# A change to a kernel

A Trainium2 kernel in raw Bass. Each change is traced through the code before it is run; then its result is given, and at the end why.

## The inputs

From the reference program:

~~~python
D_MODEL = 1024
BATCH = 1
SEQ = 512
DEPTH = 1
ROPE_THETA = 10000.0
NORM_EPS = 1e-6
GN_EPS = 1e-5
RET_HEADS = 4
RET_DK = 64
RET_DV = 128
RET_CHUNK = 128
NSA_HEADS = 8
NSA_KV_HEADS = 2
NSA_DK = 64
NSA_GROUP = NSA_HEADS // NSA_KV_HEADS
CMP_BLOCK = 32
CMP_STRIDE = 16
CMP_HID = 256
SLC_BLOCK = 64
SLC_TOPK = 16
SLC_LOCAL = 2
WINDOW = 512
NSA_QBLOCK = 128
SEL_BIG = 1e9
NEG = -1e30
D_RET = RET_HEADS * RET_DV
D_NSA = NSA_HEADS * NSA_DK
D_MIX = D_RET + D_NSA
RET_QK = RET_HEADS * RET_DK
NSA_KV = NSA_KV_HEADS * NSA_DK
NSA_GATES = 3 * NSA_HEADS
SPLITS = [RET_QK, RET_QK, D_RET, D_RET, D_NSA] + [NSA_KV] * 6 + [NSA_GATES]
IN_COLS = sum(SPLITS)
D_FF = 2816
CONV_WIDTH = 3
DEPTH_2 = 2
N_EVEN = (DEPTH_2 + 1) // 2
N_ODD = DEPTH_2 // 2
A_WIDTH = D_MODEL // 2
A_HEADS = 4
A_HEAD_DIM = A_WIDTH // A_HEADS
MLSTM_CHUNK = 128
CONV_WIDTH_2 = 5
B_WIDTH = D_MODEL - A_WIDTH
B_GROUPS = 4
B_GROUP_DIM = B_WIDTH // B_GROUPS
SGU_CHUNK = 128
C_HEADS = 16
C_NOPE = 64
C_V = 64
def setup_inputs(seed=0):
    out = dict(first_inputs(seed))
    for name, value in second_inputs(seed + 1).items():
        if name != "x":
            out[name + "_2"] = value
    return out
def setup_inputs(seed=0):
    import zlib
    import numpy as np
    out = dict(_drawn_inputs(seed))
    spreads = {}
    factors = {'ret_gn_w': 3.466,
     'cmp_k_pos': 25.682,
     'cmp_v_pos': 4.902,
     'norm_mix_post': 2.976,
     'norm_ffn_pre': 3.06,
     'norm_ffn_post': 4.345,
     'ab_norm_2': 5.133,
     'ab_head_g_2': 64.0,
     'ab_v_g_2': 8.0,
     'ab_bs_2': 8.0,
     'c_norm_2': 8.0,
     'c_q_g_2': 8.0,
     'c_kv_g_2': 22.784,
     'ffn_norm_2': 11.411,
     'final_norm_2': 22.54}
    for name, (base, spread) in spreads.items():
        noise = np.random.default_rng([zlib.crc32(name.encode()), seed]).standard_normal(out[name].shape)
        drawn = base * np.exp(spread * noise) if base else spread * noise
        out[name] = __import__('jax').numpy.asarray(drawn.astype(out[name].dtype))
    for name, factor in factors.items():
        out[name] = (out[name] * factor).astype(out[name].dtype)
    return out
~~~

## The kernel

This version passes the check below. Parts that the changes do not touch are left out, as marked.

~~~python
from contextlib import ExitStack
import numpy as np
import concourse.bass as bass
from concourse import mybir
F32 = mybir.dt.float32
F32R = mybir.dt.float32r
BF16 = mybir.dt.bfloat16
I32 = mybir.dt.int32
ACT = mybir.ActivationFunctionType
ALU = mybir.AluOpType
AX = mybir.AxisListType
P = 128
S = 512
NT = S // P
D = 1024
KD = D // P
PANEL = 1024
NEG = -1e30
HALF_SWAP = [*range(16, 32), *range(16)]
RET_Q, RET_K, RET_V, RET_G = 0, 2, 4, 8
CMP_IN, NSA_Q, NSA_K, NSA_V, NSA_GATE = 12, 14, 18, 20, 24
CMP_W1, CMP_W2, OUT1 = 25, 33, 34
FF0 = 42
FF0_CHUNKS = [8, 8, 6]
AB_GATE = FF0 + sum(2 * c + KD for c in FF0_CHUNKS)
AB_QK = AB_GATE + 1
AB_V, AB_O, AB_VB, AB_U = AB_QK + 8, AB_QK + 12, AB_QK + 16, AB_QK + 20
OUT2 = AB_U + 4
FF1 = OUT2 + KD
FF_CHUNKS = 4
C_IN = FF1 + FF_CHUNKS * 16
MLA_V = C_IN + 6
MLA = MLA_V + 2
HEADS = 16
OUT3 = MLA + HEADS
FF2 = OUT3 + KD
PANELS_USED = FF2 + FF_CHUNKS * 16
PANELS = (PANELS_USED + 2 + 3) // 4 * 4
def columns(*parts):
    at, out = 0, {}
    for name, n in parts:
        out[name] = (at, n)
        at += n
    return out, at
SMALL, SMALL_N = columns(
# ... lines 46 to 49 left out
FIRST, FIRST_N = columns(("rope_c", 512), ("rope_s", 512), ("cmp_c", 32), ("cmp_s", 32), ("decay", 2048))
SECOND, SECOND_N = columns(("sgu_b", 512), ("g_v", 512), ("ws_t", 512))
MASKS, MASKS_N = columns(("ident", 128), ("q_k", 128), ("k_q", 128), ("cmp_q_k", 128), ("cmp_k_q", 512))
def plus(v, i, k):
    return v if i is None else i * k + v
NORM_LIST = (
# ... lines 56 to 60 left out
NORM = {}
for _n, (_name, _k, _d, _e) in enumerate(NORM_LIST):
    NORM[_name] = (_n, sum(q[1] for q in NORM_LIST[:_n]), _k, _d, _e)
SPLIT_NORMS = ("mix_pre", "ffn_pre", "ab", "ffn1", "c", "ckv", "cq", "ffn2")
SPLITS_BEFORE = {}
_at = 0
for _name in SPLIT_NORMS:
    SPLITS_BEFORE[_name] = _at
    _at += NORM[_name][2]
def output_of(panel):
    return panel if panel <= CMP_W1 else panel - 2 if panel <= MLA_V else panel - 2 - 2 - HEADS
def attention_memory(sb, c, tag="a"):
    return dict(
        pr=sb("pr" + tag, [P, 4, S], F32, c), shift=sb("shift" + tag, [4, 2, S], F32R, c),
        negm=sb("negm" + tag, [P, 2, 4], F32, c), mx=sb("mx" + tag, [P, 2, 4], F32, c), w4=sb("w4" + tag, [P, 4], F32, c),
        by_token=sb("by_token" + tag, [P, 2, NT, P], F32, c), term=sb("term" + tag, [P, NT, 64], F32, c))
def build(nc, A):
    with ExitStack() as ctx:
        build_in(nc, A, ctx)
def build_in(nc, A, ctx):
    def sb(name, shape, dt, c=ctx):
        return c.enter_context(nc.sbuf_tensor(name, shape, dt))
    def sem(name):
        return ctx.enter_context(nc.semaphore(name))
    x = sb("x", [P, KD, S], F32)
# ... lines 86 to 96 left out
    ps = ctx.enter_context(nc.psum_tensor("ps", [P, 8, S], F32))
    with ExitStack() as c:
        first = sb("first", [P, FIRST_N], F32, c)
        rq_hi, rq_lo = sb("rq_hi", [P, 2, S], F32R, c), sb("rq_lo", [P, 2, S], F32R, c)
        rk_hi, rk_lo = sb("rk_hi", [P, 2, S], F32R, c), sb("rk_lo", [P, 2, S], F32R, c)
# ... lines 102 to 158 left out
    ones = small[:, SMALL["ones"][0]:SMALL["ones"][0] + P]
    ident = small[:, SMALL["ident"][0]:SMALL["ident"][0] + P]
    def col(name, n=0, k=1):
        return small[:, SMALL[name][0] + n:SMALL[name][0] + n + k]
    def mask(name):
        return masks[:, MASKS[name][0]:MASKS[name][0] + MASKS[name][1]]
    def table(t, where, name):
        return t[:, where[name][0]:where[name][0] + where[name][1]]
    raw_in = [sem(f"raw_in{n}") for n in range(4)]
    consts_in, x_in, first_in, second_in, pos_in = (sem(n) for n in (
        "consts_in", "x_in", "first_in", "second_in", "pos_in"))
    w_hi_ready, w_lo_ready, panel_read, tile_out, ev_used = (sem(n) for n in (
        "w_hi_ready", "w_lo_ready", "panel_read", "tile_out", "ev_used"))
    sq_ready, acc_ready, ss_ready, ms_ready, inv_ready, inv_diag, inv_wide, normed, n_hi, n_lo = (sem(n) for n in (
        "sq_ready", "acc_ready", "ss_ready", "ms_ready", "inv_ready", "inv_diag", "inv_wide", "normed", "n_hi", "n_lo"))
    dve_step, pool_set, x_ready, mix_ready = (sem(n) for n in ("dve_step", "pool_set", "x_ready", "mix_ready"))
    cmp_in_ready, cmp_hid_ready, cmp_ready, v_ready = (sem(n) for n in (
        "cmp_in_ready", "cmp_hid_ready", "cmp_ready", "v_ready"))
    turned, turned_high = sem("turned"), sem("turned_high")
    v_copied, q_proj, q_scaled, q_high, q_low, k_proj, k_high, k_low = (sem(n) for n in (
        "v_copied", "q_proj", "q_scaled", "q_high", "q_low", "k_proj", "k_high", "k_low"))
    ret_s, ret_p, ret_pv, ret_o = (sem(n) for n in ("ret_s", "ret_p", "ret_pv", "ret_o"))
    mx_ready, mx_done, negm_ready, negm_turned, shift_ready, s_ready, exp_done, pv_done = (sem(n) for n in (
        "mx_ready", "mx_done", "negm_ready", "negm_turned", "shift_ready", "s_ready", "exp_done", "pv_done"))
    o_used = sem("o_used")
    conv_done, gelu_done, hid_ready, hid_hi_ready, hid_lo_ready = (sem(n) for n in (
        "conv_done", "gelu_done", "hid_ready", "hid_hi_ready", "hid_lo_ready"))
    gate_raw, gate_abs, gate_exp, gate_ln, scan_sum, scan_floor, floor_exp, a_ready, a_turned, a_col = (sem(n) for n in (
        "gate_raw", "gate_abs", "gate_exp", "gate_ln", "scan_sum", "scan_floor", "floor_exp", "a_ready", "a_turned",
        "a_col"))
    vb_ms, vb_inv, sgu_ready, sgu_read, qk_conv, qk_silu = (sem(n) for n in (
        "vb_ms", "vb_inv", "sgu_ready", "sgu_read", "qk_conv", "qk_silu"))
    row_wide, row_out, ml_s, ml_diag, ml_decay, ml_p, ml_pv, ml_read, ml_o = (sem(n) for n in (
        "row_wide", "row_out", "ml_s", "ml_diag", "ml_decay", "ml_p", "ml_pv", "ml_read", "ml_o"))
    ang_ready, trig_ready = sem("ang_ready"), sem("trig_ready")
    stored = sem("stored")
    units = []
    for t in range(4):
        for half in range(2):
            for s in range(3):
# ... lines 199 to 202 left out
                units.append(dict(q=(nq_hi[r, t, :], nq_lo[r, t, :]), k=k, v=v, half=half, scale=0.125, at=at1, s=s, t=t,
                                  kind="cmp" if s == 0 else "causal", tiles=1 if s == 0 else NT, gate=s * 8 + half * 4 + t,
                                  pair=t, last=half == 1 and s == 2))
    NSA_UNITS = len(units)
    for u in range(HEADS):
# ... lines 208 to 213 left out
    MIX_BEFORE = [4 + p if p < 4 else 16 + p - 4 for p in range(12)]
# ... lines 215 to 226 left out
    X_WRITES = {}
    def down_tile(pe, dense, panel, i, tiles, hidden, c):
        dense(panel, i, moving=(hid_hi, hid_lo), tiles=tiles,
              **({} if hidden is None else dict(ready=hid_lo_ready, base=plus(hidden, c, 8))))
    def down(pe, dense, panel, tiles, hidden):
        for k in range(KD):
            down_tile(pe, dense, panel + k, None, tiles, hidden if k == 0 else None, None)
    block = ctx.enter_context(nc.Block())
    @block.sync
    def _(sp):
        for n in range(4):
            sp.dma_start(raw[:, n, :], A["panels"][n]).then_inc(raw_in[n], 16)
        with sp.Fori(1, PANELS // 4) as i:
            for n in range(4):
                sp.wait_ge(w_lo_ready, i * 4 + (n - 3))
                sp.dma_start(raw[:, n, :], A["panels"][i * 4 + n]).then_inc(raw_in[n], 16)
        first_norm = NORM["final"][1]
        for k in range(KD):
            sp.wait_ge(normed, first_norm + k + 1)
            sp.dma_start(A["out"][k], y[:, k, :]).then_inc(stored, 16)
        sp.wait_ge(stored, 16 * KD)
# ... lines 248 to 257 left out
        def inverse_root(name):
            n = NORM[name][0]
            pool.wait_ge(ms_ready, n + 1)
            nc.gpsimd.tensor_tensor(r4[:, 1, :], r4[:, 0, :], col("minus_half", 0, 4), ALU.pow).then_inc(inv_ready, 1)
# ... lines 262 to 274 left out
    def _(pe):
        def product(out, a, b, start, stop):
            nc.tensor.matmul(out, a[0], b[0], start=start, stop=False)
            nc.tensor.matmul(out, a[0], b[1], start=False, stop=False)
            return nc.tensor.matmul(out, a[1], b[0], start=False, stop=stop)
        def w(panel, a, b):
            return w_hi[:, panel % 2, a:b], w_lo[:, panel % 2, a:b]
        def dense(panel, i=None, moving=(h_hi, h_lo), tiles=KD, ready=None, base=0, most=None):
            o = output_of(panel)
            pe.wait_ge(w_lo_ready, plus(panel + 1, i, 4))
            if o >= 4:
                pe.wait_ge(tile_out, plus(o - 3, i, 4))
            for k in range(tiles):
                if ready is not None:
                    pe.wait_ge(ready, base + k + 1 if most is None else min(base + k + 1, most))
                last = product(ps[:, o % 4, :], w(panel, k * P, (k + 1) * P), (moving[0][:, k, :], moving[1][:, k, :]),
                               k == 0, k == tiles - 1)
            last.then_inc(panel_read, 1)
        def token_major(panel, width):
            o = output_of(panel)
            pe.wait_ge(tile_out, o)
            for c in range(4):
                pe.wait_ge(w_lo_ready, panel + c + 1)
                for kk in range(2):
                    for t in range(NT):
                        kt = 2 * c + kk
                        at = slice(t * P, (t + 1) * P)
                        last = product(ps[:, (o + t) % 4, 0:width], (h_hi[:, kt, at], h_lo[:, kt, at]),
                                       w(panel + c, kk * 512, kk * 512 + width), kt == 0, kt == KD - 1)
                last.then_inc(panel_read, 1)
        def norm(name):
            n, before, tiles, width, _ = NORM[name]
            pe.wait_ge(acc_ready, before + tiles)
            for t in range(NT):
                last = nc.tensor.matmul(ps[:, 6, t:t + 1], tmp[:, 2, t * P:(t + 1) * P], ones[:, 0:1], start=True, stop=True)
            last.then_inc(ss_ready, 1)
            pe.wait_ge(inv_diag, n + 1)
            if before:
                pe.wait_ge(normed, before)
            nc.tensor.matmul(ps[:, 7, :], ones, tmp[:, 3, :], start=True, stop=True).then_inc(inv_wide, 1)
        def maxima(u, tiles=range(NT)):
            n, (q, _), (k, _) = u["n"], u["q"], u["k"]
            if u["kind"] == "cmp":
                if n:
                    pe.wait_ge(mx_done, 4 * n)
                for t in range(NT):
                    out = ps[:, 2, t * 32:(t + 1) * 32]
                    nc.tensor.matmul(out, mask("ident"), mask("cmp_q_k")[:, t * 32:(t + 1) * 32], start=True, stop=False)
                    last = nc.tensor.matmul(out, q[:, t * P:(t + 1) * P], k[:, 0:32], start=False, stop=True)
                last.then_inc(mx_ready, 4)
                return
            for t in tiles:
                keys = (t + 1) * P if u["kind"] == "causal" else S
                out = ps[:, 2 + t % 2, :]
                if 4 * n + t >= 2:
                    pe.wait_ge(mx_done, 4 * n + t - 1)
                last = nc.tensor.matmul(out[:, 0:keys], q[:, t * P:(t + 1) * P], k[:, 0:keys], start=True,
                                        stop=u["kind"] != "causal")
                if u["kind"] == "causal":
                    last = nc.tensor.matmul(out[:, keys - P:keys], mask("ident"), mask("q_k"), start=False, stop=True)
                last.then_inc(mx_ready, 1)
        def turn(u):
            n = u["n"]
            pe.wait_ge(negm_ready, n + 1)
            if n:
                pe.wait_ge(shift_ready, n)
            if n >= 2:
                pe.wait_ge(o_used, n - 1)
            nc.tensor.matmul(ps[0:4, 6 + n % 2, 384:512], u["at"]["negm"][:, n % 2, :], ident, start=True,
                             stop=True).then_inc(negm_turned, 1)
        def scores(u, kt):
            n, m = u["n"], u["first"] + kt
            a = kt * P if u["kind"] == "causal" else 0
            out = ps[:, 4 + m % 2, :]
            pe.wait_ge(shift_ready, n + 1)
            if m >= 2:
                pe.wait_ge(exp_done, m - 1)
            nc.tensor.matmul(out[:, a:S], ones_r[:, :], u["at"]["shift"][:, n % 2, a:S], start=True, stop=False)
            if u["kind"] == "causal":
                nc.tensor.matmul(out[:, a:a + P], mask("ident"), mask("k_q"), start=False, stop=False)
            if u["kind"] == "cmp":
                nc.tensor.matmul(out[:, :], mask("ident"), mask("cmp_k_q"), start=False, stop=False)
            k = (u["k"][0][:, kt * P:(kt + 1) * P], u["k"][1][:, kt * P:(kt + 1) * P])
            product(out[:, a:S], k, (u["q"][0][:, a:S], u["q"][1][:, a:S]), False, True).then_inc(s_ready, 1)
        def values(u, kt):
            n, m = u["n"], u["first"] + kt
            pe.wait_ge(exp_done, m + 1)
            if kt == 0 and n >= 2:
                pe.wait_ge(o_used, n - 1)
            for t in range(kt if u["kind"] == "causal" else 0, NT):
                last = nc.tensor.matmul(ps[:, 6 + n % 2, t * 65:(t + 1) * 65], u["at"]["pr"][:, m % 4, t * P:(t + 1) * P],
                                        u["v"](kt), start=kt == 0 and t == 0, stop=kt == u["tiles"] - 1,
                                        skip_group_check=True)
            last.then_inc(pv_done, 1)
        def turn_pair(u):
            pe.wait_ge(o_used, u["n"] + 1)
            if u["k_mix"] % 8:
                pe.wait_ge(mix_ready, MIX_BEFORE[u["pair"]])
            for t in range(NT):
                last = nc.tensor.transpose(ps[:, 1, t * P:(t + 1) * P], u["at"]["by_token"][:, u["pair"] % 2, t, :], ident)
            last.then_inc(turned, 1)
        pe.wait_ge(consts_in, 32)
        pe.wait_ge(x_in, 16)
# ... lines 378 to 386 left out
        pe.wait_ge(tile_out, o - 3)
        for t in range(NT):
            for k in range(KD):
                at = slice(t * P, (t + 1) * P)
# ... lines 391 to 419 left out
        for h in range(4):
            r = slice(64 * (h % 2), 64 * (h % 2) + 64)
            def ret_values(m, kt):
                pe.wait_ge(ret_p, m + 1)
                nc.tensor.matmul(ps[:, h % 2, kt * P:S], rv[:, kt, h * P:(h + 1) * P], at1["pr"][:, m % 4, kt * P:S],
                                 start=kt == 0, stop=kt == NT - 1).then_inc(ret_pv, 1)
            if h >= 2:
                pe.wait_ge(ret_o, h - 1)
            for kt in range(NT):
                m = 4 * h + kt
                if m >= 2:
                    pe.wait_ge(ret_p, m - 1)
                at = slice(kt * P, (kt + 1) * P)
                product(ps[:, 4 + m % 2, kt * P:S], (rk_hi[r, h // 2, at], rk_lo[r, h // 2, at]),
                        (rq_hi[r, h // 2, kt * P:S], rq_lo[r, h // 2, kt * P:S]), True, True).then_inc(ret_s, 1)
                if kt:
                    ret_values(m - 1, kt - 1)
# ... lines 437 to 441 left out
        pe.wait_ge(cmp_ready, 3)
        nsa = units[:NSA_UNITS]
        pe.wait_ge(mix_ready, 4)
        maxima(nsa[0])
        maxima(nsa[1])
        turn(nsa[0])
        for n, u in enumerate(nsa):
            ahead = nsa[n + 2] if n + 2 < NSA_UNITS else None
            apart = ahead is not None and ahead["kind"] != "cmp"
            scores(u, 0)
            if u["tiles"] > 1:
                scores(u, 1)
            if ahead is not None:
                maxima(ahead, range(0, 1))
            values(u, 0)
            if apart:
                maxima(ahead, range(1, 2))
            if n + 1 < NSA_UNITS:
                turn(nsa[n + 1])
            if n and nsa[n - 1]["last"]:
                turn_pair(nsa[n - 1])
            if u["tiles"] > 1:
                scores(u, 2)
                values(u, 1)
            if apart:
                maxima(ahead, range(2, 3))
            if u["tiles"] > 1:
                scores(u, 3)
                values(u, 2)
            if apart:
                maxima(ahead, range(3, 4))
            if u["tiles"] > 1:
                values(u, 3)
        turn_pair(nsa[-1])
        def dense_run(panel, count, **first):
            for j in range(4):
                dense(panel + j, **(first if j == 0 else {}))
            if count > 4:
                with pe.Fori(1, count // 4) as i:
                    for j in range(4):
                        dense(panel + j, i)
        dense_run(OUT1, KD, ready=mix_ready, base=0)
        norm("mix_post")
        norm("ffn_pre")
        panel, hidden = FF0, 0
        for c, tiles in enumerate(FF0_CHUNKS):
# ... lines 488 to 495 left out
        for panel in range(AB_QK, AB_V):
            dense(panel)
        for t in range(NT):
            if t == 0:
                pe.wait_ge(a_ready, 1)
            last = nc.tensor.matmul(ps[:, 6, t * 64:(t + 1) * 64], la[:, t * P:(t + 1) * P], ident[0:64, 0:64],
                                    start=True, stop=True)
        last.then_inc(a_turned, 1)
# ... lines 504 to 518 left out
        def row(n, h, d, src):
            if n:
                pe.wait_ge(row_out, n)
            nc.tensor.matmul(ps[:, 7, :], ident[0:64, 32 * d + h:32 * d + h + 1].to_broadcast([64, P]), src[:, :],
                             start=True, stop=True).then_inc(row_wide, 1)
        for h in range(4):
            if h:
# ... lines 526 to 531 left out
            def ml_values(m, kt, d, order):
                pe.wait_ge(ml_p, 8 * h + m + 1)
                a, b = (kt * P, S) if d == 0 else (0, (kt + 1) * P)
                begins, ends = kt == (0 if d == 0 else 3), kt == 2
                wt = weights[:, m % 4, a:b]
                nc.tensor.matmul(ps[:, 2 * d, a:b], av[:, kt, h * P:(h + 1) * P], wt, start=begins, stop=ends)
                nc.tensor.matmul(ps[:, 2 * d + 1, a:b], ones, wt, start=begins, stop=ends).then_inc(ml_pv, 1)
            def ml_scores(n, kt):
                if 4 * h + n >= 2:
                    pe.wait_ge(ml_p, 8 * h + 2 * n - 2)
                at = slice(kt * P, (kt + 1) * P)
                product(ps[:, 4 + n % 2, :], (aq_hi[:, 4 + h, at], aq_lo[:, 4 + h, at]), (aq_hi[:, h, :], aq_lo[:, h, :]),
                        True, True).then_inc(ml_s, 1)
            ml_scores(0, 0)
            ml_scores(1, 3)
# ... lines 547 to 559 left out
        def feed_forward(panel, base, hidden, name):
            norm(name)
            dense_run(panel, 8, ready=n_lo, base=SPLITS_BEFORE[name])
            down(pe, dense, panel + 8, 8, hidden)
            with pe.Fori(0, FF_CHUNKS - 1) as c:
                with pe.Fori(0, 2) as j:
                    for n in range(4):
                        dense(panel + 16 + n, c * 4 + j)
                for k in range(4):
                    down_tile(pe, dense, panel + 24 + k, c * 4, 8, hidden + 8 if k == 0 else None, c)
                for k in range(4):
                    down_tile(pe, dense, panel + 28 + k, c * 4, 8, None, None)
# ... lines 572 to 592 left out
        def project_q(n):
            pe.wait_ge(w_lo_ready, MLA + n + 1)
            if n:
                pe.wait_ge(k_low, n)
            for k in range(3):
                last = product(ps[:, 0, :], w(MLA + n, k * P, (k + 1) * P), (cq_hi[:, k, :], cq_lo[:, k, :]), k == 0, k == 2)
            last.then_inc(q_proj, 1)
        def project_k(n):
            pe.wait_ge(q_scaled, n + 1)
            for k in range(2):
                a = 384 + k * P
                last = product(ps[0:64, 0, :], w(MLA + n, a, a + 64), (cq_hi[:, 3 + k, :], cq_lo[:, 3 + k, :]), k == 0, k == 1)
            last.then_inc(panel_read, 1)
        mla = units[NSA_UNITS:]
        project_q(0)
        project_k(0)
        project_q(1)
        project_k(1)
        pe.wait_ge(k_low, 1)
        maxima(mla[0])
        turn(mla[0])
        for n, u in enumerate(mla):
            more = n + 1 < HEADS
            scores(u, 0)
            scores(u, 1)
            if more:
                pe.wait_ge(k_low, n + 2)
                maxima(mla[n + 1], range(0, 2))
            values(u, 0)
            scores(u, 2)
            if more:
                maxima(mla[n + 1], range(2, 4))
            values(u, 1)
            scores(u, 3)
            if n + 2 < HEADS:
                project_q(n + 2)
            values(u, 2)
            if more:
                turn(mla[n + 1])
            if n and mla[n - 1]["last"]:
                turn_pair(mla[n - 1])
            if n + 2 < HEADS:
                project_k(n + 2)
            values(u, 3)
        turn_pair(mla[-1])
        dense_run(OUT3, KD, ready=mix_ready, base=16)
        feed_forward(FF2, 0, sum(FF0_CHUNKS) + 8 * FF_CHUNKS, "ffn2")
        norm("final")
    @block.scalar
    def _(act):
        def split(panel, i=None):
            act.wait_ge(raw_in[panel % 4], plus(16 * (panel // 4 + 1), i, 16))
            if panel >= 2:
                act.wait_ge(panel_read, plus(panel - 1, i, 4))
            nc.scalar.activation(w_hi[:, panel % 2, :], raw[:, panel % 4, :], ACT.Copy).then_inc(w_hi_ready, 1)
        def out(o, func, read, i=None, cols=S, bias=0.0, n=1):
            act.wait_ge(panel_read, plus(read, i, 4))
            if o >= 4:
                act.wait_ge(ev_used, plus(o - 3, i, 4))
            nc.scalar.activation(ev[:, o % 4, 0:cols], ps[:, o % 4, 0:cols], func, bias=bias).then_inc(tile_out, n)
        def step(panel, func=ACT.Copy, i=None, **more):
            act.wait_ge(panel_read, plus(panel + 1, i, 4))
            split(panel + 2, i)
            out(output_of(panel), func, panel + 1, i, **more)
        def token_major(panel, func, cols):
            for c in range(4):
                split(panel + c + 2)
            for t in range(NT):
                out(output_of(panel) + t, func, panel + 4, cols=cols)
        def step_run(panel, count, func=ACT.Copy):
            with act.Fori(0, count // 4) as i:
                for j in range(4):
                    step(panel + j, func, i)
        def squares(name, ready, value):
            _, before, tiles, _, _ = NORM[name]
            act.wait_ge(ready, value)
            for k in range(tiles):
                m = before + k
                if m >= 2:
                    act.wait_ge(acc_ready, m - 1)
                nc.scalar.activation(tmp[:, m % 2, :], norm_source[name][:, k, :], ACT.Square).then_inc(sq_ready, 1)
        def highs(name):
            _, before, tiles, _, _ = NORM[name]
            for k in range(tiles):
                act.wait_ge(normed, before + k + 1)
                nc.scalar.activation(norm_split[name][0][:, k, :], tmp[:, (before + k) % 2, :], ACT.Copy).then_inc(n_hi, 1)
        act.dma_start(small[:], A["small"]).then_inc(consts_in, 16)
        act.dma_start(masks[:], A["masks"]).then_inc(consts_in, 16)
        act.dma_start(x[:], A["x"].rearrange("k p s -> p k s")).then_inc(x_in, 16)
        act.dma_start(first[:], A["first"]).then_inc(first_in, 16)
        split(0)
        split(1)
# ... lines 685 to 691 left out
        for panel in range(CMP_IN, NSA_V):
            step(panel)
        token_major(NSA_V, ACT.Copy, 256)
        step(NSA_GATE, ACT.Sigmoid, cols=P)
        for kv in range(2):
# ... lines 697 to 701 left out
        split(CMP_W2 + 2)
        out(CMP_W1 + 4, ACT.Copy, CMP_W2 + 1, cols=62)
        out(CMP_W1 + 5, ACT.Copy, CMP_W2 + 1, cols=64)
        out(CMP_W1 + 6, ACT.Copy, CMP_W2 + 1, cols=64)
        for h in range(4):
            act.wait_ge(ret_pv, 4 * (h + 1))
            if h >= 2:
                act.wait_ge(normed, NORM[f"ret{h - 2}"][1] + 1)
            nc.scalar.activation(ret_out[:, h % 2, :], ps[:, h % 2, :], ACT.Copy).then_inc(ret_o, 1)
            squares(f"ret{h}", ret_o, h + 1)
        def weights_of(u, kt):
            m = u["first"] + kt
            a = kt * P if u["kind"] == "causal" else 0
            act.wait_ge(s_ready, m + 1)
            if m >= 4:
                act.wait_ge(pv_done, m - 3)
            nc.scalar.activation(u["at"]["pr"][:, m % 4, a:S], ps[:, 4 + m % 2, a:S], ACT.Exp,
                                 scale=u["scale"]).then_inc(exp_done, 1)
        def pair_high(u):
            act.wait_ge(turned, u["pair"] + 1)
            nc.scalar.activation(h_hi[:, u["k_mix"], :], ps[:, 1, :], ACT.Copy).then_inc(turned_high, 1)
        act.wait_ge(normed, NORM["ret3"][1] + 1)
        nsa = units[:NSA_UNITS]
        for n, u in enumerate(nsa):
            for kt in range(u["tiles"]):
                weights_of(u, kt)
                if kt == 0 and n and nsa[n - 1]["last"]:
                    pair_high(nsa[n - 1])
        pair_high(nsa[-1])
        step_run(OUT1, KD)
        squares("mix_post", ev_used, FF0_O)
        squares("ffn_pre", x_ready, KD)
        highs("ffn_pre")
        def hidden_high(k, slot, ready, value):
            act.wait_ge(ready, value)
            nc.scalar.activation(hid_hi[:, k, :], hid_f[:, slot, :], ACT.Copy).then_inc(hid_hi_ready, 1)
        panel, hidden = FF0, 0
        for tiles in FF0_CHUNKS:
            def pair(j, i=None, skip=False):
                a = panel + 2 * j
                step(a, i=i)
                step(a + 1, i=i)
                act.wait_ge(ev_used, plus(output_of(a) + 1, i, 4))
                if hidden + j or i is not None:
                    act.wait_ge(hid_ready, plus(hidden + j, i, 2))
                nc.scalar.activation(act_t[:], conv_t[:, 0, :], ACT.Gelu_apprx_tanh).then_inc(gelu_done, 1)
                if not skip:
                    hidden_high(plus(j - 1, i, 2), (j - 1) % 2, hid_ready, plus(hidden + j, i, 2))
            pair(0, skip=True)
            pair(1)
            with act.Fori(1, tiles // 2) as i:
# ... lines 753 to 783 left out
        for h in range(4):
            if h:
                act.wait_ge(ml_read, 2 * h)
            for n in range(4):
                act.wait_ge(row_wide, 4 * h + n + 1)
                nc.scalar.activation(rows[:, n, :], ps[:, 7, :], ACT.Copy).then_inc(row_out, 1)
            for n, kt in enumerate((0, 3, 1, 2)):
                for d in range(2):
# ... lines 792 to 803 left out
        def feed_forward(panel, name):
            squares(name, ev_used, output_of(panel))
            highs(name)
            def chunk(c):
                o = output_of(panel)
                def tile(k, i, skip=False):
                    step(panel + k, ACT.Relu, i)
                    if not skip:
                        hidden_high(k - 1, (k - 1) % 2, ev_used, plus(o + k, i, 4))
                i = None if c is None else c * 4
                for k in range(8):
                    tile(k, i, k == 0)
                hidden_high(7, 1, ev_used, plus(o + 8, i, 4))
                for k in range(8):
                    step(panel + 8 + k, ACT.Copy, i)
            with act.Fori(0, FF_CHUNKS) as c:
                chunk(c)
# ... lines 821 to 834 left out
        for j in range(8):
            t, half = j % 4, j // 4
            act.wait_ge(*((v_ready, j + 1) if j < 7 else (panel_read, MLA)))
            nc.scalar.activation(mla_v[:, t, 8 * half:8 * half + 8, 0:64], ps[:, j % 4, :].rearrange("p (h d) -> p h d", h=8),
                                 ACT.Copy).then_inc(v_copied, 1)
        def q_of(n):
            act.wait_ge(q_scaled, n + 1)
            nc.scalar.activation(qf_hi[:, n % 2, :], q_f[:, :], ACT.Copy).then_inc(q_high, 1)
        def k_of(n):
            act.wait_ge(panel_read, MLA + n + 1)
            nc.scalar.activation(kf_hi[0:64, n % 2, :], ps[0:64, 0, :], ACT.Copy).then_inc(k_high, 1)
            split(MLA + n + 2)
        mla = units[NSA_UNITS:]
        split(MLA)
        split(MLA + 1)
        for n in range(2):
            q_of(n)
            k_of(n)
        for n, u in enumerate(mla):
            for kt in range(4):
                weights_of(u, kt)
            if n + 2 < HEADS:
                q_of(n + 2)
            if n and mla[n - 1]["last"]:
                pair_high(mla[n - 1])
            if n + 2 < HEADS:
                k_of(n + 2)
        pair_high(mla[-1])
        step_run(OUT3, KD)
        feed_forward(FF2, "ffn2")
        squares("final", ev_used, output_of(PANELS_USED))
    @block.vector
    def _(dve):
        V = nc.vector
        so_far, loop = {}, {"i": None, "each": {}}
        def signal(ins, s, n=1, wait=True):
            so_far[s] = so_far.get(s, 0) + n
            ins.then_inc(s, n)
            if wait:
                dve.wait_ge(s, plus(so_far[s], loop["i"], loop["each"].get(s, 0)))
        def link(ins):
            signal(ins, dve_step)
        def enter(i, each, first=0):
            for s, k in each.items():
                so_far[s] = so_far.get(s, 0) - k * first
            loop["i"], loop["each"], loop["start"], loop["first"] = i, each, dict(so_far), first
        def leave(turns):
            for s, k in loop["each"].items():
                assert so_far.get(s, 0) - loop["start"].get(s, 0) == k, s
                so_far[s] += k * (turns - 1 + loop["first"])
            loop["i"], loop["each"] = None, {}
        def low(panel, i=None):
            dve.wait_ge(w_hi_ready, plus(panel + 1, i, 4))
            signal(V.tensor_tensor(w_lo[:, panel % 2, :], raw[:, panel % 4, :], w_hi[:, panel % 2, :].bitcast(F32),
                            ALU.subtract), w_lo_ready, wait=False)
        def take(panel, i=None, extra=0):
            low(panel + 2, i)
            o = output_of(panel)
            dve.wait_ge(tile_out, plus(o + 1, i, 4))
            return ev[:, o % 4, :]
        def take_four(panel):
            for c in range(4):
                low(panel + c + 2)
            for t in range(NT):
                dve.wait_ge(tile_out, output_of(panel) + t + 1)
                yield t, ev[:, (output_of(panel) + t) % 4, :]
        def used(ins):
            signal(ins, ev_used)
        def parts(hi, lo, src):
            link(V.tensor_copy(hi, src))
            return V.tensor_tensor(lo, src, hi.bitcast(F32), ALU.subtract)
        def wide(t4, n=P):
            return t4.unsqueeze(2).to_broadcast([t4.shape[0], 4, n])
        def fours(t):
            return t.rearrange("p (a b) -> p a b", a=4)
        def rope(src, dst, c, s, swapped):
            link(V.stream_shuffle(swapped, src, HALF_SWAP))
            link(V.tensor_tensor(swapped, swapped, s, ALU.mult))
            link(V.tensor_tensor(dst, src, c, ALU.mult))
            link(V.tensor_tensor(dst, dst, swapped, ALU.add))
# ... lines 915 to 930 left out
        def scaled(name, k, gain, out=None):
            m = NORM[name][1] + k
            out = tmp[:, m % 2, :] if out is None else out
            signal(V.scalar_tensor_tensor(out, norm_source[name][:, k, :], gain, ps[:, 7, :], ALU.mult, ALU.mult), normed)
# ... lines 935 to 939 left out
            def lower(k):
                dve.wait_ge(n_hi, at + k + 1)
                signal(V.tensor_tensor(lo[:, k, :], tmp[:, (before + k) % 2, :], hi[:, k, :].bitcast(F32), ALU.subtract), n_lo)
# ... lines 943 to 949 left out
        def norm_add(name):
            inverse(name)
            _, before, tiles, _, _ = NORM[name]
            for k in range(tiles):
                scaled(name, k, col(norm_gain[name], k))
                dve.wait_ge(normed, before + k + 1)
                signal(V.tensor_tensor(x[:, k, :], x[:, k, :], tmp[:, (before + k) % 2, :], ALU.add), x_ready)
        def norm_head(name, gain, gate, k):
            inverse(name)
            before = NORM[name][1]
            t = tmp[:, before % 2, :]
            scaled(name, 0, gain)
            dve.wait_ge(normed, before + 1)
            link(V.tensor_tensor(t, t, gate, ALU.mult))
            signal(parts(h_hi[:, k, :], h_lo[:, k, :], t), mix_ready)
        def take_run(panel, n, each):
            with dve.Fori(0, n // 4) as i:
                enter(i, {ev_used: 4, w_lo_ready: 4})
                for j in range(4):
                    each(j, i, take(panel + j, i))
                leave(n // 4)
# ... lines 971 to 977 left out
        def rope_parts(src, hi, lo):
            rope(src, tmp[:, 2, :], c64, s64, tmp[:, 3, :])
            used(parts(hi, lo, tmp[:, 2, :]))
# ... lines 981 to 1054 left out
                signal(V.tensor_tensor(at1["pr"][:, m % 4, kt * P:S], ps[:, 4 + m % 2, kt * P:S],
                                decay[:, 512 * h:512 * h + S - kt * P], ALU.mult), ret_p)
            if h:
                norm_head(f"ret{h - 1}", col("gn", h - 1), rg[:, h - 1, :], h - 1)
        norm_head("ret3", col("gn", 3), rg[:, 3, :], 3)
        def largest(u, tiles=range(NT)):
            n, at = u["n"], u["at"]
            if u["kind"] == "cmp":
                if tiles.start == 0:
                    dve.wait_ge(mx_ready, 4 * n + 4)
                    signal(V.tensor_reduce(at["mx"][:, n % 2, :], ps[:, 2, 0:P].rearrange("p (a b) -> p a b", a=4), AX.X,
                                           ALU.max), mx_done, 4, wait=False)
            else:
                for t in tiles:
                    keys = (t + 1) * P if u["kind"] == "causal" else S
                    dve.wait_ge(mx_ready, 4 * n + t + 1)
                    signal(V.tensor_reduce(at["mx"][:, n % 2, t:t + 1], ps[:, 2 + t % 2, 0:keys], AX.X, ALU.max), mx_done,
                           wait=False)
            if tiles.stop < NT:
                return
            dve.wait_ge(mx_done, 4 * n + 4)
            signal(V.tensor_scalar(at["negm"][:, n % 2, :], at["mx"][:, n % 2, :], -1e20, -1.0, ALU.max, ALU.mult), negm_ready,
                   wait=False)
        def shift_of(u):
            n = u["n"]
            dve.wait_ge(negm_turned, n + 1)
            signal(V.tensor_tensor(fours(u["at"]["shift"][:, n % 2, :]),
                                   ps[0:4, 6 + n % 2, 384:512].unsqueeze(1).to_broadcast([4, 4, P]),
                                   ident[0:4, 0:4].unsqueeze(2).to_broadcast([4, 4, P]), ALU.mult), shift_ready, wait=False)
        def result(u):
            n, at = u["n"], u["at"]
            dve.wait_ge(pv_done, u["first"] + u["tiles"])
            if u["pair"] % 4 >= 2 and u["half"] == 0 and u["s"] == 0:
                dve.wait_ge(turned, u["pair"] - 1)
            by = ps[:, 6 + n % 2, 0:NT * 65].rearrange("p (t d) -> p t d", t=NT)
            w4 = at["w4"][:].unsqueeze(2)
            if u["gate"] is None:
                link(V.reciprocal(w4, by[:, :, 64:65]))
            else:
                link(V.tensor_scalar(w4, by[:, :, 64:65], 1e-30, None, ALU.max))
                link(V.reciprocal(at["w4"][:], at["w4"][:]))
                link(V.tensor_tensor(at["w4"][:], at["w4"][:], gates[:, :, u["gate"]], ALU.mult))
            total = at["by_token"][:, u["pair"] % 2, :, 64 * u["half"]:64 * u["half"] + 64]
            if u["s"] == 0:
                signal(V.tensor_tensor(total, by[:, :, 0:64], wide(at["w4"][:], 64), ALU.mult), o_used)
            else:
                link(V.tensor_tensor(at["term"][:], by[:, :, 0:64], wide(at["w4"][:], 64), ALU.mult))
                signal(V.tensor_tensor(total, total, at["term"][:], ALU.add), o_used)
        def pair_low(u):
            dve.wait_ge(turned_high, u["pair"] + 1)
            k = u["k_mix"]
            signal(V.tensor_tensor(h_lo[:, k, :], ps[:, 1, :], h_hi[:, k, :].bitcast(F32), ALU.subtract), mix_ready, wait=False)
        nsa = units[:NSA_UNITS]
        largest(nsa[0])
        largest(nsa[1])
        shift_of(nsa[0])
        for n, u in enumerate(nsa):
            if n:
                result(nsa[n - 1])
            if n + 2 < NSA_UNITS:
                largest(nsa[n + 2], range(0, 2))
# ... lines 1116 to 1129 left out
        def hidden_low(k, slot, value):
            dve.wait_ge(hid_hi_ready, value)
            signal(V.tensor_tensor(hid_lo[:, k, :], hid_f[:, slot, :], hid_hi[:, k, :].bitcast(F32), ALU.subtract), hid_lo_ready)
        panel, hidden = FF0, 0
        for c, tiles in enumerate(FF0_CHUNKS):
# ... lines 1135 to 1139 left out
                    def tap(n):
                        at = plus(conv0 + (2 * q + side) * 3 + n, i, 12)
                        return small[:, at:at + 1] if i is None else small[:, bass.ds(at, 1)]
# ... lines 1143 to 1159 left out
            def gather(j, i, src):
                k = plus(j, i, 4)
                if c == 0:
                    used(V.tensor_copy(y[:, k, :], src))
                else:
                    used(V.tensor_tensor(y[:, k, :], y[:, k, :], src, ALU.add))
# ... lines 1166 to 1182 left out
        def scan_all(op):
            for n in range(9):
                a, b = n % 2, 1 - n % 2
                V.tensor_tensor(scan[0:32, b, mid], scan[0:32, a, mid], scan[0:32, a, 256 - 2 ** n:768 - 2 ** n], op)
                link(V.tensor_tensor(scan[32:64, b, mid], scan[32:64, a, mid], scan[32:64, a, 256 + 2 ** n:768 + 2 ** n], op))
# ... lines 1188 to 1201 left out
            def tap(k):
                return small[:, conv1 + 5 * n + k:conv1 + 5 * n + k + 1]
            def add_tap(k, a, b):
                return V.scalar_tensor_tensor(t[:, a:b], src[:, a + k - 2:b + k - 2], tap(k), t[:, a:b], ALU.mult, ALU.add)
# ... lines 1206 to 1228 left out
        def gt_u(g):
            return gt[:, g, :] if g < 3 else qk_f[:, 0, :]
# ... lines 1231 to 1268 left out
        def feed_forward(panel, name, hidden):
            norm_split_of(name)
            o = output_of(panel)
            with dve.Fori(0, FF_CHUNKS) as c:
                enter(c, {ev_used: 16, w_lo_ready: 16, hid_lo_ready: 8})
                i = c * 4
                for k in range(8):
                    src = take(panel + k, i)
                    used(V.tensor_tensor(hid_f[:, k % 2, :], src, src, ALU.mult))
                    if k:
                        hidden_low(k - 1, (k - 1) % 2, plus(hidden + k, c, 8))
                hidden_low(7, 1, plus(hidden + 8, c, 8))
                for k in range(8):
                    src = take(panel + 8 + k, i)
                    used(V.tensor_tensor(x[:, k, :], x[:, k, :], src, ALU.add))
                leave(FF_CHUNKS)
        def add_to_x(j, i, src):
            used(V.tensor_tensor(x[:, plus(j, i, 4), :], x[:, plus(j, i, 4), :], src, ALU.add))
# ... lines 1287 to 1293 left out
        TWO_PI, MAGIC = 2 * np.pi, 1.5 * 2.0 ** 23
# ... lines 1295 to 1326 left out
        def q_scale(n):
            dve.wait_ge(q_proj, n + 1)
            if n:
                dve.wait_ge(q_low, n)
            signal(V.tensor_tensor(q_f[:, :], ps[:, 0, :], q_turn[:, :], ALU.mult), q_scaled, wait=False)
        def q_lower(n):
            dve.wait_ge(q_high, n + 1)
            signal(V.tensor_tensor(qf_lo[:, n % 2, :], q_f[:, :], qf_hi[:, n % 2, :].bitcast(F32), ALU.subtract), q_low,
                   wait=False)
        def k_lower(n):
            dve.wait_ge(k_high, n + 1)
            dve.wait_ge(q_low, n + 1)
            signal(V.tensor_tensor(kf_lo[0:64, n % 2, :], ps[0:64, 0, :], kf_hi[0:64, n % 2, :].bitcast(F32), ALU.subtract),
                   k_low, wait=False)
            low(MLA + n + 2)
        mla = units[NSA_UNITS:]
# ... lines 1343 to 1375 left out
def swapped_order():
    return np.concatenate([np.arange(0, 16), np.arange(32, 48), np.arange(16, 32), np.arange(48, 64)])
def by_feature(w, cols):
    cols = np.asarray(cols)
    out = np.zeros((len(cols) // P, P, PANEL), np.float32)
    for n in range(len(cols) // P):
        c = cols[n * P:(n + 1) * P]
        block = np.zeros((w.shape[0], P), np.float32)
        block[:, c >= 0] = w[:, c[c >= 0]]
        kt = w.shape[0] // P
        out[n, :, :kt * P] = block.reshape(kt, P, P).transpose(1, 0, 2).reshape(P, kt * P)
    return out
def by_token(w, width):
    out = np.zeros((4, P, 2, 512), np.float32)
    out[:, :, :, :width] = w.reshape(4, 2, P, width).transpose(0, 2, 1, 3)
    return out.reshape(4, P, PANEL)
# ... lines 1392 to 1416 left out
    def down(w, at, tiles):
        part = w[at * P:(at + tiles) * P]
        return by_feature(part, np.arange(D))
    up, dn = a["ffn_w_up"][0], a["ffn_w_down"][0]
    half, at = up.shape[1] // 2, 0
    for tiles in FF0_CHUNKS:
# ... lines 1423 to 1432 left out
    def feed_forward(n):
        for c in range(FF_CHUNKS):
            out.append(by_feature(a["ffn_w1_2"][n], np.arange(c * 1024, (c + 1) * 1024)))
            out.append(down(a["ffn_w2_2"][n], c * 8, 8))
# ... lines 1437 to 1441 left out
    mla = np.zeros((HEADS, P, PANEL), np.float32)
# ... lines 1443 to 1455 left out
def lay_small(a):
    out = np.zeros((P, SMALL_N), np.float32)
    def put(name, value):
        at, n = SMALL[name]
        out[:, at:at + n] = value
    def columns_of(v):
        return np.asarray(v).reshape(-1, P).T
# ... lines 1463 to 1476 left out
    at = SMALL["gate_b"][0]
# ... lines 1478 to 1480 left out
    put("freq", np.tile(freq, 8)[:, None])
    put("rope_sign", np.tile(np.repeat([-1.0, 1.0], 16), 4)[:, None])
    put("minus_half", -0.5)
    return out
def rope_tables(positions):
    inv = 1.0 / (np.float32(10000.0) ** (np.arange(0, 64, 2, dtype=np.float32) / np.float32(64)))
    ang = (positions.astype(np.float32)[:, None] * inv.astype(np.float32)[None, :]).astype(np.float64)
    p = np.arange(P)
    f = p % 16 + 16 * (p // 32 % 2)
    sign = np.where(p % 32 < 16, -1.0, 1.0)
    return np.cos(ang)[:, f].T, np.sin(ang)[:, f].T * sign[:, None]
def lay_first():
    out = np.zeros((P, FIRST_N), np.float32)
    def put(name, value):
        at = FIRST[name][0]
        out[:, at:at + value.shape[1]] = value
# ... lines 1497 to 1507 left out
def lay_second(a):
    out = np.zeros((P, SECOND_N), np.float32)
    out[:, 0:512] = a["ab_bs_2"][0].reshape(1, 512)
    out[:, 512:1024] = a["ab_v_g_2"][0][None, :]
    out[:, 1024:] = a["ab_ws_2"][0].transpose(2, 0, 1).reshape(P, 512)
    return out
def lay_masks(dtype):
    out = np.zeros((P, MASKS_N), np.float32)
    def put(name, value):
        out[:, MASKS[name][0]:MASKS[name][0] + value.shape[1]] = value
# ... lines 1518 to 1527 left out
def kernel(**inputs):
# ... lines 1529 to 1538 left out
    dram = {name[3:]: nc.dram_tensor(name, v.shape, mybir.dt.from_np(v.dtype), kind="ExternalInput").ap()
            for name, v in arrays.items()}
    dram["out"] = nc.dram_tensor("out_0", (KD, P, S), F32, kind="ExternalOutput").ap()
# ... lines 1542 to 1545 left out
~~~

## The check

Each version is built for the chip and then run in the instruction-level simulator with its race detector on. The run must end, and the outputs must be finite and agree with the reference within bounds. A version can fail by a data race, a semaphore race, a deadlock, NaN or inf, wrong values, a read of memory that it has not written, or a refusal by the build. The simulator fills memory that was never written with NaN and refuses most reads of bytes that still belong to an earlier tile. The race detector takes semaphore waits and drains, with what follows from them, as order. Queue order serves between TensorE's matmuls and transposes, except in the row-tile case below; on another engine it does not order a compute instruction's write after an earlier compute instruction's read, whatever the distance. It also counts as data races, when nothing orders them, two engines on one PSUM bank and 32-partition quadrant, reads included; two matmuls from different row tiles of one tiling mode into one bank and quadrant; and two Pool instructions in which different Q7 cores both read or both write the same 16 partitions, the cores being counted from each operand's start partition. A wait on an engine's compute instruction covers its earlier compute instructions. Most reads of SBUF or PSUM bytes last written under another tensor's name are refused, padding included.

## Change 1, to the kernel above

~~~diff
--- before.py
+++ after.py
@@ -73,7 +73,7 @@
     return dict(
         pr=sb("pr" + tag, [P, 4, S], F32, c), shift=sb("shift" + tag, [4, 2, S], F32R, c),
         negm=sb("negm" + tag, [P, 2, 4], F32, c), mx=sb("mx" + tag, [P, 2, 4], F32, c), w4=sb("w4" + tag, [P, 4], F32, c),
-        by_token=sb("by_token" + tag, [P, 2, NT, P], F32, c), term=sb("term" + tag, [P, NT, 64], F32, c))
+        osb=sb("osb" + tag, [65, 2, S], F32, c), by_token=sb("by_token" + tag, [P, 2, NT, P], F32, c), term=sb("term" + tag, [P, NT, 64], F32, c))
 def build(nc, A):
     with ExitStack() as ctx:
         build_in(nc, A, ctx)
@@ -180,7 +180,7 @@
     ret_s, ret_p, ret_pv, ret_o = (sem(n) for n in ("ret_s", "ret_p", "ret_pv", "ret_o"))
     mx_ready, mx_done, negm_ready, negm_turned, shift_ready, s_ready, exp_done, pv_done = (sem(n) for n in (
         "mx_ready", "mx_done", "negm_ready", "negm_turned", "shift_ready", "s_ready", "exp_done", "pv_done"))
-    o_used = sem("o_used")
+    o_used, o_out, o_turned = sem("o_used"), sem("o_out"), sem("o_turned")
     conv_done, gelu_done, hid_ready, hid_hi_ready, hid_lo_ready = (sem(n) for n in (
         "conv_done", "gelu_done", "hid_ready", "hid_hi_ready", "hid_lo_ready"))
     gate_raw, gate_abs, gate_exp, gate_ln, scan_sum, scan_floor, floor_exp, a_ready, a_turned, a_col = (sem(n) for n in (
@@ -338,9 +338,9 @@
             pe.wait_ge(negm_ready, n + 1)
             if n:
                 pe.wait_ge(shift_ready, n)
-            if n >= 2:
-                pe.wait_ge(o_used, n - 1)
-            nc.tensor.matmul(ps[0:4, 6 + n % 2, 384:512], u["at"]["negm"][:, n % 2, :], ident, start=True,
+            if n:
+                pe.wait_ge(o_used, n)
+            nc.tensor.matmul(ps[0:4, 7, 384:512], u["at"]["negm"][:, n % 2, :], ident, start=True,
                              stop=True).then_inc(negm_turned, 1)
         def scores(u, kt):
             n, m = u["n"], u["first"] + kt
@@ -358,14 +358,21 @@
             product(out[:, a:S], k, (u["q"][0][:, a:S], u["q"][1][:, a:S]), False, True).then_inc(s_ready, 1)
         def values(u, kt):
             n, m = u["n"], u["first"] + kt
+            a = kt * P if u["kind"] == "causal" else 0
             pe.wait_ge(exp_done, m + 1)
-            if kt == 0 and n >= 2:
-                pe.wait_ge(o_used, n - 1)
-            for t in range(kt if u["kind"] == "causal" else 0, NT):
-                last = nc.tensor.matmul(ps[:, 6 + n % 2, t * 65:(t + 1) * 65], u["at"]["pr"][:, m % 4, t * P:(t + 1) * P],
-                                        u["v"](kt), start=kt == 0 and t == 0, stop=kt == u["tiles"] - 1,
-                                        skip_group_check=True)
-            last.then_inc(pv_done, 1)
+            if kt == 0 and n:
+                pe.wait_ge(o_out, n)
+            nc.tensor.matmul(ps[0:65, 6, a:S], u["v"](kt), u["at"]["pr"][:, m % 4, a:S], start=kt == 0,
+                             stop=kt == u["tiles"] - 1).then_inc(pv_done, 1)
+        def turn_result(u):
+            n = u["n"]
+            pe.wait_ge(o_out, n + 1)
+            if n:
+                pe.wait_ge(o_used, n)
+            for t in range(NT):
+                last = nc.tensor.transpose(ps[:, 7, t * 65:(t + 1) * 65], u["at"]["osb"][:, n % 2, t * P:(t + 1) * P],
+                                           ident[0:65, 0:65])
+            last.then_inc(o_turned, 1)
         def turn_pair(u):
             pe.wait_ge(o_used, u["n"] + 1)
             if u["k_mix"] % 8:
@@ -451,6 +458,8 @@
             scores(u, 0)
             if u["tiles"] > 1:
                 scores(u, 1)
+            if n:
+                turn_result(nsa[n - 1])
             if ahead is not None:
                 maxima(ahead, range(0, 1))
             values(u, 0)
@@ -472,6 +481,7 @@
                 maxima(ahead, range(3, 4))
             if u["tiles"] > 1:
                 values(u, 3)
+        turn_result(nsa[-1])
         turn_pair(nsa[-1])
         def dense_run(panel, count, **first):
             for j in range(4):
@@ -615,6 +625,8 @@
             more = n + 1 < HEADS
             scores(u, 0)
             scores(u, 1)
+            if n:
+                turn_result(mla[n - 1])
             if more:
                 pe.wait_ge(k_low, n + 2)
                 maxima(mla[n + 1], range(0, 2))
@@ -634,6 +646,7 @@
             if n + 2 < HEADS:
                 project_k(n + 2)
             values(u, 3)
+        turn_result(mla[-1])
         turn_pair(mla[-1])
         dense_run(OUT3, KD, ready=mix_ready, base=16)
         feed_forward(FF2, 0, sum(FF0_CHUNKS) + 8 * FF_CHUNKS, "ffn2")
@@ -717,6 +730,12 @@
                 act.wait_ge(pv_done, m - 3)
             nc.scalar.activation(u["at"]["pr"][:, m % 4, a:S], ps[:, 4 + m % 2, a:S], ACT.Exp,
                                  scale=u["scale"]).then_inc(exp_done, 1)
+        def result_of(u):
+            n = u["n"]
+            act.wait_ge(pv_done, u["first"] + u["tiles"])
+            if n >= 2:
+                act.wait_ge(o_turned, n - 1)
+            nc.scalar.activation(u["at"]["osb"][:, n % 2, :], ps[0:65, 6, :], ACT.Copy).then_inc(o_out, 1)
         def pair_high(u):
             act.wait_ge(turned, u["pair"] + 1)
             nc.scalar.activation(h_hi[:, u["k_mix"], :], ps[:, 1, :], ACT.Copy).then_inc(turned_high, 1)
@@ -725,8 +744,11 @@
         for n, u in enumerate(nsa):
             for kt in range(u["tiles"]):
                 weights_of(u, kt)
+                if kt == 0 and n:
+                    result_of(nsa[n - 1])
                 if kt == 0 and n and nsa[n - 1]["last"]:
                     pair_high(nsa[n - 1])
+        result_of(nsa[-1])
         pair_high(nsa[-1])
         step_run(OUT1, KD)
         squares("mix_post", ev_used, FF0_O)
@@ -853,12 +875,15 @@
         for n, u in enumerate(mla):
             for kt in range(4):
                 weights_of(u, kt)
+                if kt == 0 and n:
+                    result_of(mla[n - 1])
             if n + 2 < HEADS:
                 q_of(n + 2)
             if n and mla[n - 1]["last"]:
                 pair_high(mla[n - 1])
             if n + 2 < HEADS:
                 k_of(n + 2)
+        result_of(mla[-1])
         pair_high(mla[-1])
         step_run(OUT3, KD)
         feed_forward(FF2, "ffn2")
@@ -1079,14 +1104,14 @@
             n = u["n"]
             dve.wait_ge(negm_turned, n + 1)
             signal(V.tensor_tensor(fours(u["at"]["shift"][:, n % 2, :]),
-                                   ps[0:4, 6 + n % 2, 384:512].unsqueeze(1).to_broadcast([4, 4, P]),
+                                   ps[0:4, 7, 384:512].unsqueeze(1).to_broadcast([4, 4, P]),
                                    ident[0:4, 0:4].unsqueeze(2).to_broadcast([4, 4, P]), ALU.mult), shift_ready, wait=False)
         def result(u):
             n, at = u["n"], u["at"]
-            dve.wait_ge(pv_done, u["first"] + u["tiles"])
+            dve.wait_ge(o_turned, n + 1)
             if u["pair"] % 4 >= 2 and u["half"] == 0 and u["s"] == 0:
                 dve.wait_ge(turned, u["pair"] - 1)
-            by = ps[:, 6 + n % 2, 0:NT * 65].rearrange("p (t d) -> p t d", t=NT)
+            by = ps[:, 7, 0:NT * 65].rearrange("p (t d) -> p t d", t=NT)
             w4 = at["w4"][:].unsqueeze(2)
             if u["gate"] is None:
                 link(V.reciprocal(w4, by[:, :, 64:65]))
~~~

### Trace

1. The hunks in order.
 - `attention_memory` gains `osb` [65, 2, S] F32, 4096 bytes per partition, for tags at1 and MLA.
 - Semaphores `o_out` and `o_turned` are added beside `o_used`.
 - `turn`: the guard `n >= 2: o_used >= n - 1` becomes `n: o_used >= n`; the output moves from bank `6 + n % 2` to bank 7, columns 384:512, partitions 0:4.
 - `values`: four matmuls [128, 65] into bank `6 + n % 2` become one [65, a:S] into bank 6, guarded by `o_out >= n`.
 - `turn_result` is new: four transposes of `osb[:, n % 2]` into bank 7, columns 0:260, then `o_turned`.
 - PE loops: `turn_result(prev)` after `scores(u, 0)` and `scores(u, 1)`, and once at the end, for both nsa and mla.
 - ACT: `result_of` copies `ps[0:65, 6, :]` into `osb` and increments `o_out`; it is called after `weights_of(u, 0)` of the next unit, and at the end.
 - DVE: `shift_of` reads bank 7; `result` waits `o_turned >= n + 1` and reads bank 7.

2. `osb` and the semaphores. Every row of `osb` that is read, 0:65 by 0:512, is written by `result_of` first: `turn_result` waits `o_out >= n + 1`, and the copy covers 65 partitions and 512 columns. The SBUF total cannot be formed, since the allocations are mostly left out. Growth is 4 KiB per attention memory. Two more semaphores are small beside the 256 on the core, of which some are reserved.

3. Legality of the new `values`. The stationary operand is `u["v"](kt)`, formerly the moving operand with 65 columns, now 128 rows by 65 columns. The moving operand is `pr[:, m % 4, a:S]`, up to 512 columns. The output is [65, S - a] fp32, at most 2048 bytes, which is one bank. Both operands are the same tensors as before with their roles exchanged, so `out = v.T @ pr` has shape [65, tokens], with the denominator in row 64. The first key tile has a = 0 and start=True, so all 512 columns are begun before the narrower causal tiles add to their ranges. The shapes hold.

4. Legality of the transposes. The input is [65, 128] fp32, the identity [65, 65], the output [128, 65] at columns 65t of bank 7. The last ends at column 260, short of column 384 where `turn` writes. For a transpose, clearing the bank's bits is harmless since nothing accumulates there. ACT reads 65 partitions of PSUM and writes SBUF from partition 0, which is legal.

5. Does the first use of bank 7 collide with earlier reads? The norm of `ret3` ends with DVE reading `ps[:, 7, :]` in `scaled`, before `mix_ready` reaches 4. PE does `pe.wait_ge(mix_ready, 4)` before `maxima(nsa[0])` and `turn(nsa[0])`. That wait orders the bank.

6. The PE queue is traced from the start of nsa, with the number in each wait.
 - `turn(nsa[0])`: n = 0, waits `negm_ready >= 1`. DVE's `largest(nsa[0])` supplies it. PE writes bank 7 and `negm_turned` = 1.
 - DVE: `largest(nsa[1])`, then `shift_of(nsa[0])`, so `shift_ready` = 1.
 - Iteration n = 0: the unit is cmp with `tiles=1`. `scores(u, 0)` waits `shift_ready >= 1`, and `s_ready` becomes 1. There is no `scores(u, 1)`. `if n:` is false, so no `turn_result`.
 - `maxima(nsa[2], range(0, 1))`: waits `mx_done >= 7`; units 0 and 1 give 4 + 4 = 8, so it passes.
 - `values(u, 0)`: waits `exp_done >= 1`; ACT's `weights_of(nsa[0], 0)` gives it. `if kt == 0 and n` is false. `pv_done` = 1.
 - `maxima(nsa[2], range(1, 2))`: waits `mx_done >= 8`, which passes.
 - `turn(nsa[1])`: n = 1. It waits `negm_ready >= 2`, given by `largest(nsa[1])`; `shift_ready >= 1`, given; and now `pe.wait_ge(o_used, n)` with n = 1, so `o_used >= 1`.

7. Who can raise `o_used` to 1? In the printed code only `result` increments it, and `o_used` = 1 means `result(nsa[0])` has finished. `result(nsa[0])` begins with `dve.wait_ge(o_turned, n + 1)`, that is `o_turned >= 1`. The only increment of `o_turned` is in `turn_result`, and `turn_result(nsa[0])` stands in PE's iteration n = 1, after `scores(nsa[1], 0)` and `scores(nsa[1], 1)`. PE is still in iteration 0, at a wait in its own stream ahead of that call. PE therefore waits for an increment that depends on a later instruction of its own.

8. Could the cycle be opened by another engine? On ACT, `result_of(nsa[0])` follows `weights_of(nsa[1], 0)`, which waits `s_ready >= m + 1` with m = 1. The second `s_ready` comes from `scores(nsa[1], 0)`, itself behind `turn(nsa[1])` and its `shift_ready >= 2`. So `o_out` also stays at 0 and the circle has a second branch. On DVE the rest of the nsa loop is left out, but no order of those calls can produce `o_turned`, which PE alone makes. TensorE's reorder window only pulls weight loads ahead of matmuls, which does not carry it past a semaphore wait.

9. Was the removed wait different here? The old `turn(nsa[1])` had `if n >= 2`, so it had no `o_used` wait; for n = 2, in iteration 1, it needed `o_used >= 1` from `result(nsa[0])`, which then needed only `pv_done`. The new count asks for one unit more while the result now arrives one stage later.

10. Middle and last trips, were they reached. In iteration n, `turn(nsa[n + 1])` needs `o_used >= n + 1`, which needs `turn_result(nsa[n])` of iteration n + 1. With n = 10 it needs 11 while at most 10 can exist. `turn(mla[n + 1])` stands before `turn_result(mla[n])` in the same way. The fault is in every trip.

11. Remaining places. `values` of unit n + 1 waits `o_out >= n + 1` before overwriting bank 6, so the ACT copy is clear of it. `result_of` waits `o_turned >= n - 1` before it reuses slot `n % 2`, which covers the transposes of unit n - 2. `turn_result` for n waits `o_used >= n`, so the DVE reads of bank 7 for unit n - 1 are over. Between `turn` and `shift_of` in the same bank, `turn_result(nsa[n - 1])` is issued after `scores(u, 0)`, which has waited `shift_ready >= n + 1`. These orders are sound but the program does not reach them.

12. Weighing. No conflict shows before the stop: bank 7 is ordered by `mix_ready`, as is bank 6 after the norm of `ret3`, and in this loop bank 6 gets only unit 0's values. An SBUF refusal for `osb` is possible and cannot be summed. The circular wait at `turn(nsa[1])` is certain on every schedule: PE on `o_used >= 1`, DVE on `o_turned >= 1`, ACT on `s_ready >= 2`. The forecast is a deadlock in the first NSA iteration.

Verdict before the run: it deadlocks (chance of passing: 2 in 100).

### Result

The version deadlocked.

~~~text
DeadlockException: Deadlock detected!
simulate(): machine quiescent with 51 timeline(s) still parked — deadlock:
  core 0 I-11831: parked on SemWait { wait: SyncWait { sync_type: semaphore, id: 149, ant_name: Some("negm_turned"), wait_mode: sem_ge_imm, wait_value: Some(2), wait_reg: None }, receive_overhead_ns: 7 }
  core 0 I-1305: parked on SemWait { wait: SyncWait { sync_type: semaphore, id: 154, ant_name: Some("o_used"), wait_mode: sem_ge_imm, wait_value: Some(1), wait_reg: None }, receive_overhead_ns: 29 }
[cut]
~~~

## Trying a fix

Step 7 found it: the line parked on `o_used` >= 1 is PE in `turn(nsa[1])`, ahead of `turn_result(nsa[0])`. The other line, `negm_turned` >= 2, is DVE in `shift_of(nsa[1])`, waiting for that same turn. Step 10 gives the same fault for `mla`.

~~~diff
--- before.py
+++ after.py
@@ -339,6 +339,6 @@
             if n:
                 pe.wait_ge(shift_ready, n)
-            if n:
-                pe.wait_ge(o_used, n)
+            if n >= 2:
+                pe.wait_ge(o_used, n - 1)
             nc.tensor.matmul(ps[0:4, 7, 384:512], u["at"]["negm"][:, n % 2, :], ident, start=True,
                              stop=True).then_inc(negm_turned, 1)
~~~

In iteration n, `turn` of unit n + 1 now needs `o_used` >= n, fed by `turn_result` of unit n - 1 earlier in that iteration. This covers the last DVE read of bank 7's result; `shift_ready` covers the other. Unit n's transposes come later, behind `shift_ready`. The build reached simulation, so `osb` fits. Left-out DVE order and first MLA use of bank 7 are the remaining risks, both likely sound. Chance of passing: 88 in 100.

The patched version passed the check.

The pass confirms that the guard in `turn` was the fault, and shows no race on bank 7, the risk the forecast left to unprinted DVE lines and the first MLA use; the patched version was not run on a chip. The patch cures the cycle for the NSA and MLA units alike, since both call the same `turn`. It keeps `osb`, the transposes and the single bank 6 output, and gives up only the two lines of the new guard in `turn`, which are put back as they were.

## Why change 1 failed

PE executes its waits in stream order, as the code of `turn` and `turn_result` shows, so a count it waits for must not depend on an instruction that it issues after the wait. Before the change, `turn` had `if n >= 2` with `n - 1`, and the `result` that supplies this count needed no PE work later than the previous trip.

A chip would hang too (not run). The Trainium skill's page on debugging hangs names unsatisfiable semaphore waits as a cause.

The trace in hindsight. The forecast was right, and steps 6 and 7 decided it.

Step 12 is false in "DVE on `o_turned >= 1`": the message shows DVE stopped in `shift_of(nsa[1])`, before `result(nsa[0])`. That order lies in left-out lines.

Step 10 is false in "The fault is in every trip": there are 4 × 2 × 3 = 24 NSA units, and `if n + 1 < NSA_UNITS` leaves 23 trips with a `turn`; the MLA loop has 15 of 16.

Step 1 is loose in "four matmuls [128, 65]": the old loop ran from `kt` for a causal unit, so it issued 4 - kt of them, and four only for `kt` = 0 or a unit that is not causal. The forecast does not rest on it.

The patched version, which keeps `osb` and the transposes, settles the doubts about space and operand legality in steps 2 to 4 and the bank orders of step 11, for the check only.

To carry over. When a change adds a PE stage between a result and the semaphore that frees its bank, check each PE wait on that semaphore against the place of the new stage in PE's own stream, with numbers for the first trip. A wait that counts a unit whose new stage is issued later can never be met.
